# A change to a kernel

A Trainium2 kernel in raw Bass. Each change is traced through the code before it is run; then its result is given, and at the end why.

## The inputs

From the reference program:

~~~python
D_MODEL = 1024
BATCH = 1
SEQ = 512
DEPTH = 2
ROPE_THETA = 500000.0
NORM_EPS = 1e-6
Q_BLOCK = 128
NEG_INF = -1e30
MLA_HEADS = 8
MLA_Q_RANK = 256
MLA_KV_RANK = 128
MLA_NOPE_DIM = 64
MLA_ROPE_DIM = 32
MLA_V_DIM = 64
MLA_QK_DIM = MLA_NOPE_DIM + MLA_ROPE_DIM
NSA_HEADS = 8
NSA_KV_HEADS = 2
NSA_GROUP = NSA_HEADS // NSA_KV_HEADS
NSA_HEAD_DIM = 64
NSA_ROT_DIM = NSA_HEAD_DIM // 4
NSA_BRANCHES = 3
CMP_LEN = 32
CMP_STRIDE = 16
CMP_HIDDEN = 128
SLC_LEN = 64
SLC_TOPK = 16
WINDOW = 512
FORCE_SCORE = 1e6
D_MIX = MLA_HEADS * MLA_V_DIM + NSA_HEADS * NSA_HEAD_DIM
D_FF = 2816
CONV_WIDTH = 3
IN_SPLITS = (MLA_Q_RANK, MLA_KV_RANK, MLA_ROPE_DIM, NSA_HEADS * NSA_HEAD_DIM,
             NSA_BRANCHES * 2 * NSA_KV_HEADS * NSA_HEAD_DIM, NSA_HEADS * NSA_BRANCHES)
IN_COLS = sum(IN_SPLITS)
SPLIT_POINTS = tuple(int(v) for v in np.cumsum(IN_SPLITS)[:-1])
kernel_name = 'hybrid_mla_nsa_convffn'
_drawn_inputs = setup_inputs
def setup_inputs(seed: int = 0) -> dict:
    key = jax.random.key(seed)
    ks = jax.random.split(key, 20)
    def nrm(k, shape, scale):
        return jax.random.normal(k, shape, jnp.float32) * scale
    return {
        'x': nrm(ks[0], (BATCH, SEQ, D_MODEL), 1.0),
        'attn_norm': 1.0 + nrm(ks[1], (DEPTH, D_MODEL), 0.02),
        'w_in': nrm(ks[2], (DEPTH, D_MODEL, IN_COLS), D_MODEL ** -0.5),
        'mla_q_norm': 1.0 + nrm(ks[3], (DEPTH, MLA_Q_RANK), 0.02),
        'mla_kv_norm': 1.0 + nrm(ks[4], (DEPTH, MLA_KV_RANK), 0.02),
        'mla_w_uq': nrm(ks[5], (DEPTH, MLA_Q_RANK, MLA_HEADS * MLA_QK_DIM), MLA_Q_RANK ** -0.5),
        'mla_w_ukv': nrm(ks[6], (DEPTH, MLA_KV_RANK, MLA_HEADS * (MLA_NOPE_DIM + MLA_V_DIM)), MLA_KV_RANK ** -0.5),
        'nsa_gate_bias': nrm(ks[7], (DEPTH, NSA_HEADS * NSA_BRANCHES), 0.02),
        'nsa_cmp_pos': nrm(ks[8], (DEPTH, 2, CMP_LEN, NSA_HEAD_DIM), 0.1),
        'nsa_cmp_w1': nrm(ks[9], (DEPTH, 2, CMP_LEN * NSA_HEAD_DIM, CMP_HIDDEN), (CMP_LEN * NSA_HEAD_DIM) ** -0.5),
        'nsa_cmp_b1': nrm(ks[10], (DEPTH, 2, CMP_HIDDEN), 0.02),
        'nsa_cmp_w2': nrm(ks[11], (DEPTH, 2, CMP_HIDDEN, NSA_HEAD_DIM), CMP_HIDDEN ** -0.5),
        'w_out': nrm(ks[12], (DEPTH, D_MIX, D_MODEL), D_MIX ** -0.5),
        'ffn_norm': 1.0 + nrm(ks[13], (DEPTH, D_MODEL), 0.02),
        'ffn_w_up': nrm(ks[14], (DEPTH, D_MODEL, 2 * D_FF), D_MODEL ** -0.5),
        'ffn_conv_w': nrm(ks[15], (DEPTH, CONV_WIDTH, 2 * D_FF), CONV_WIDTH ** -0.5),
        'ffn_conv_b': nrm(ks[16], (DEPTH, 2 * D_FF), 0.02),
        'ffn_w_down': nrm(ks[17], (DEPTH, D_FF, D_MODEL), D_FF ** -0.5),
        'final_norm': 1.0 + nrm(ks[18], (D_MODEL,), 0.02),
    }
def setup_inputs(seed=0):
    import zlib
    import numpy as np
    out = dict(_drawn_inputs(seed))
    spreads = {}
    factors = {'attn_norm': 6.397,
     'mla_q_norm': 8.0,
     'mla_kv_norm': 8.0,
     'nsa_gate_bias': 8.0,
     'nsa_cmp_b1': 8.0,
     'ffn_conv_b': 2.718,
     'final_norm': 8.37,
     'ffn_norm': 3.126}
    for name, (base, spread) in spreads.items():
        noise = np.random.default_rng([zlib.crc32(name.encode()), seed]).standard_normal(out[name].shape)
        drawn = base * np.exp(spread * noise) if base else spread * noise
        out[name] = __import__('jax').numpy.asarray(drawn.astype(out[name].dtype))
    for name, factor in factors.items():
        out[name] = (out[name] * factor).astype(out[name].dtype)
    return out
~~~

## The kernel

This version passes the check below. Parts that the changes do not touch are left out, as marked.

~~~python
from contextlib import ExitStack
import numpy as np
import concourse.bass as bass
from concourse import mybir
F32 = mybir.dt.float32
F32R = mybir.dt.float32r
BF16 = mybir.dt.bfloat16
ALU = mybir.AluOpType
ACT = mybir.ActivationFunctionType
AX = mybir.AxisListType.X
P = 128
D = 1024
S = 512
L = 2
T = S // P
# ... lines 16 to 19 left out
H = 8
QR, KVR, ROPE, NOPE, VD = 256, 128, 32, 64, 64
QK = NOPE + ROPE
HD = 64
ROT = HD // 4
G = 2
BR = 3
GROUP = H // G
CLEN, CSTRIDE, CHID = 32, 16, 128
NC = (S - CLEN) // CSTRIDE + 1
NCP = NC + 1
DFF = 2816
FT = DFF // P
TAPS = 3
COL_Q = QR + KVR + ROPE
COL_KV = COL_Q + H * HD
COL_GATE = COL_KV + BR * 2 * G * HD
COLS = COL_GATE + H * BR
# ... lines 38 to 40 left out
MT = CLEN * HD // P
LAT = 3
KP_LAST = (1, 2, 3, 0)
CMP_COLS = 2 * NCP
U_MLA = (H // 2) * T
U_NSA = H * T
U = U_MLA + U_NSA
# ... lines 48 to 52 left out
C_TAP, C_CB = 0, TAPS * 2 * FT
C_POS = C_CB + 2 * FT
C_B1 = C_POS + 2 * MT
C_END = C_B1 + 2
# ... lines 57 to 63 left out
POS_DOWN = POS_UP + 2 * FT
POS_END = POS_DOWN + FT
PERIOD = -(-POS_END // SLOTS) * SLOTS
DOWN_TURNS = FT // SLOTS - 2
# ... lines 68 to 70 left out
SPLIT_POS = [p for p in RAW_POS if not POS_CMP <= p < POS_CMP + 4]
MLA_POS = [POS_UKV, POS_UQ, POS_UQ + 1]
USED_POS = [p for p in SPLIT_POS if p not in MLA_POS]
CMP_POS = list(range(POS_CMP, POS_CMP + 4))
LOADS_PER_SLOT = [sum(p % SLOTS == s for p in RAW_POS) for s in range(SLOTS)]
# ... lines 76 to 84 stand in the diff
    "hi_done": len(SPLIT_POS), "lo_done": len(SPLIT_POS), "split_used": len(USED_POS), "cmp_used": 4,
    "win_acc": CH * (T - 1), "pj_act": CH * T // 2, "pj_dve": CH * T // 2,
    "lat_sq": 1, "lat_ready": 1, "kpe_ready": 1, "lat_tp": 4, "cols_tp": 1, "lat_hi": 4,
    "lat_lo": 3, "kpe_lo": 1, "cols_ready": 1,
    "q_roped": 1, "k_roped": 1, "gate_in": 1, "gate_exp": 1, "gates_ready": 1,
    "v_acc": T, "v_ready": T, "qk_acc": 2 * H, "qf_done": H, "qh_done": H, "kh_done": H, "q_ready": H, "kl_done": H,
# ... lines 91 to 98 stand in the diff
}
CREDIT = {"x_done": T, "hn_done": 1, "lo_done": SLOTS, "split_used": SLOTS}
def at(s, l, n):
    return l * PER_LAYER[s.name] + (n + CREDIT.get(s.name, 0))
def nth(positions, pos):
# ... lines 104 to 112 left out
def rope_tables(dim):
    inv = (np.float32(THETA) ** (-np.arange(0, dim, 2, dtype=np.float32) / np.float32(dim))).astype(np.float32)
    ang = np.arange(S, dtype=np.float32)[:, None] * inv[None, :]
    return np.cos(ang).astype(np.float32), np.sin(ang).astype(np.float32)
def shape_constants():
    c, s = rope_tables(ROT)
    nsa = np.concatenate([c, c, -s, s], 1)
    c, s = rope_tables(ROPE)
    mla = np.concatenate([c, c, -s, s], 1)
    rope = np.concatenate([nsa, mla], 1).reshape(T, P, 2 * (ROT + ROPE)).transpose(1, 0, 2)
    table = np.concatenate([np.ones((NOPE, S)), np.concatenate([c, c], 1).T, np.concatenate([-s, s], 1).T], 0)
    table = table * QK ** -0.5
    q = np.arange(P)
    causal = np.where(q[None, :] <= q[:, None], 0.0, NEG)
    end = np.arange(NCP) * CSTRIDE + CLEN - 1
    pos = np.arange(T)[None, :, None] * P + q[:, None, None]
    cmask = np.where((end[None, None, :] <= pos) & (np.arange(NCP) < NC), 0.0, NEG)
    rowok = (pos[:, :, 0] >= CLEN - 1) * 1.0
    f = lambda a: np.ascontiguousarray(a, dtype=np.float32)
    return {"c_rope": f(rope), "c_table": f(table), "c_causal": f(causal), "c_ident": f(np.eye(P)),
            "c_cmask": f(cmask), "c_rowok": f(rowok)}
class Steps:
    def __init__(self, per_layer):
        self.per_layer, self.base, self.n = per_layer, 0, 0
    def layer(self, l):
        self.base, self.n = l * self.per_layer, 0
    def end_layer(self, name):
        assert self.n == self.per_layer, (name, self.n)
    def next(self):
        self.n += 1
        return self.base + self.n
    def loop(self, j, per_turn):
        self.outer = (self.base, self.n)
        self.base, self.n = self.base + self.n + j * per_turn, 0
    def end_loop(self, turns, per_turn):
        assert self.n == per_turn, ("turn", self.n)
        self.base, self.n = self.outer[0], self.outer[1] + turns * per_turn
def hybrid_layers(nc, a, out):
    with ExitStack() as ctx:
        def sb(name, shape, dt=F32, scope=ctx):
            return scope.enter_context(nc.sbuf_tensor(name, shape, dt))
# ... lines 154 to 180 left out
        rowok = sb("rowok", [P, T])
        cols = sb("cols", [P, C_END])
        lat_g = sb("lat_g", [P, QR + KVR])
        gate_b = sb("gate_b", [P, H * BR])
# ... lines 185 to 197 left out
        gate_e = sb("gate_e", [P, T, H * BR])
        gates = sb("gates", [P, T, H * BR])
        hid = sb("hid", [P, 2, G, NCP])
        hid_b = sb("hid_b", [P, 2])
        v_cmp = sb("v_cmp", [P, G, HD])
        cstat = sb("cstat", [P, 3, T, H])
        tmp_pool = sb("tmp_pool", [P, 2, H, ROT])
# ... lines 205 to 210 left out
        vm = sb("vm", [P, T, H * VD], F32, attn)
        attn.close()
        ffn = ExitStack()
        g_all = sb("g_all", [P, FT, S], F32, ffn)
# ... lines 215 to 219 left out
        pts = [probs_t, probs_t1]
        rows = probs_t[:, :, :].rearrange("p a (b c) -> p (a b) c", c=P)
        hn = probs[:, 0:2, :, :].rearrange("p s a n -> p s (a n)")
        norm_g = probs[:, 2, :, :].rearrange("p a n -> p (a n)")
        KCZ = 2 * P - NCP
# ... lines 225 to 231 stand in the diff
        def sem(name):
            return ctx.enter_context(nc.semaphore(name))
        x_done = sem("x_done")
        sd_done = sem("sd_done")
        hn_done = sem("hn_done")
# ... lines 237 to 278 left out
        it_act = sem("it_act")
        k_twice = sem("k_twice")
        it_dve = sem("it_dve")
        pos_ready = sem("pos_ready")
# ... lines 283 to 289 stand in the diff
        kvc_ready = sem("kvc_ready")
        cs_acc = sem("cs_acc")
# ... lines 292 to 299 stand in the diff
        t0_done = sem("t0_done")
        conv_done = sem("conv_done")
        silu_done = sem("silu_done")
        g_done = sem("g_done")
# ... lines 304 to 316 left out
        act_chain = ctx.enter_context(nc.semaphore("act_chain"))
        dve_chain = ctx.enter_context(nc.semaphore("dve_chain"))
        pool_chain = ctx.enter_context(nc.semaphore("pool_chain"))
        def settle(eng):
            eng.sem_inc(settled, 1)
        block = ctx.enter_context(nc.Block())
        consts = [(causal, "c_causal"), (table, "c_table"), (rope, "c_rope"),
                  (cmask, "c_cmask"), (rowok, "c_rowok")]
        SMALL = 9
        def wslot(buf, pos, shape):
            n = int(np.prod(shape))
# ... lines 328 to 385 left out
        def landed(l, pos, turns=0):
            return (l * LOADS_PER_SLOT[pos % SLOTS] + slot_loads(pos) + turns) * 16
        def split(l, pos, turn=0):
            return at(lo_done, l, nth(SPLIT_POS, pos) + turn)
        def used(l, pos, turn=0):
            return at(split_used, l, nth(USED_POS, pos) + turn)
        def pieces_map(pos):
            if POS_UQ <= pos < POS_UQ + 2:
                d = lambda b: b[:, pos % SLOTS, :].rearrange("p (h c) -> p h c", h=H)
                r = lambda b: b[:, pos % SLOTS, 0:H * QK].rearrange("p (h c) -> p h c", h=H)
# ... lines 396 to 399 left out
            whole = lambda b: b[:, pos % SLOTS, 0:n].unsqueeze(1)
            return [(whole, whole, (0, n), (0, n))]
        def split_hi(act, l, pos, turn=0, turns=0):
            act.wait_ge(raw_loaded[(pos) % SLOTS], landed(l, pos, turns))
            back, prev = split_before_in_slot(pos)
            if prev in MLA_POS:
                act.wait_ge(qk_acc, at(qk_acc, l, 2 * H))
# ... lines 407 to 411 left out
        def split_lo(dve, l, pos, turn=0):
            dve.wait_ge(hi_done, at(hi_done, l, nth(SPLIT_POS, pos) + turn))
            for d, r, (d0, d1), (r0, r1) in pieces_map(pos):
                last = nc.vector.tensor_tensor(d(w_lo)[:, :, d0:d1], r(raw)[:, :, r0:r1],
                                               d(w_hi)[:, :, d0:d1].bitcast(F32), ALU.subtract)
# ... lines 417 to 420 left out
        def unit(u):
            if u < U_MLA:
                return MLA_ORDER[u % T], u // T
            return NSA_ORDER[u % T], H // 2 + (u - U_MLA) // T // 2
        def score_banks(u):
            n = (unit(u)[0] + 1) * P
            if u >= U_MLA and 2 * n <= S:
                return ps[:, 2 * (u % 2), 0:2 * n].rearrange("p (a n) -> p a n", a=2)
# ... lines 429 to 435 stand in the diff
                s = rope[:, t, ROT:2 * ROT].rearrange("p (a b) -> p a b", a=2).unsqueeze(1)\
                    .broadcast_to([P, heads, 2, ROT // 2])
                m0, m1 = tmp_pool[:, 0, 0:heads, :], tmp_pool[:, 1, 0:heads, :]
                tt(m0, v, c, ALU.mult)
                swapped = v.rearrange("p h (a b) -> p h a b", a=2)[:, :, ::-1, :]
                tt(m1.rearrange("p h (a b) -> p h a b", a=2), swapped, s, ALU.mult).then_inc(pool_chain, 1)
                pool.wait_ge(pool_chain, ch.next())
                return tt(v, m0, m1, ALU.add)
            with pool.Fori(0, L) as l:
                ch.layer(l)
                pool.wait_ge(hn_done, at(hn_done, l, 0))
                settle(pool)
                pool.dma_start(norm_g[:, :], a["attn_norm"][bass.ds(l, 1), :].broadcast_to([P, D])).then_inc(g_loaded, 16)
                pool.wait_ge(x_done, at(x_done, l, 1 - T))
                settle(pool)
                bd = lambda v, n: v.broadcast_to([P, n])
# ... lines 452 to 454 left out
                pool.dma_start(gate_b[:, :], bd(a["nsa_gate_bias"][bass.ds(l, 1), :], H * BR)).then_inc(small_loaded, 16)
# ... lines 456 to 458 left out
                pool.dma_start(rows[0:2 * FT, 0:TAPS, :], a["ffn_conv_w"][bass.ds(l, 1), :, :]
                               .rearrange("o a (f p) -> f (o a) p", p=P)).then_inc(small_loaded, 16)
                pool.dma_start(rows[0:2 * FT, TAPS, :], a["ffn_conv_b"][bass.ds(l, 1), :]
# ... lines 462 to 469 left out
                tt(gate_e[:, :, :], proj[:, :, COL_GATE:COLS],
                   gate_b[:, :].unsqueeze(1).broadcast_to([P, T, H * BR]), ALU.add).then_inc(gate_in, 1)
                for t in range(T):
                    last = rotate(t, proj[:, t, COL_Q:COL_KV].rearrange("p (h d) -> p h d", h=H)[:, :, 0:ROT], H)
                    last.then_inc(pool_chain, 1)
                    pool.wait_ge(pool_chain, ch.next())
                pool.sem_inc(q_roped, 1)
                for t in range(T):
                    for b in range(BR):
                        c0 = COL_KV + b * 2 * G * HD
                        last = rotate(t, proj[:, t, c0:c0 + G * HD].rearrange("p (h d) -> p h d", h=G)[:, :, 0:ROT], G)
                        last.then_inc(pool_chain, 1)
                        pool.wait_ge(pool_chain, ch.next())
                pool.sem_inc(k_roped, 1)
                for kv in range(2):
# ... lines 485 to 496 stand in the diff
                        own, other = halves(e)
# ... lines 498 to 503 stand in the diff
                ch.end_layer("pool")
            pool.wait_ge(hn_done, at(hn_done, L, 0))
            pool.dma_start(norm_g[:, :], a["final_norm"].rearrange("(o d) -> o d", o=1).broadcast_to([P, D]))\
                .then_inc(g_loaded, 16)
        @block.scalar
        def _(act):
# ... lines 510 to 512 left out
            ch = Steps(2 * T + 1)
            activate = nc.scalar.activation
            def norm_stats(l, w, t):
                act.wait_ge(x_done, at(x_done, l, w * T + t + 1 - T))
                activate(ps[:, 2 * t:2 * t + 2, :], x[:, t, :].rearrange("p (a n) -> p a n", a=2), ACT.Square,
                                 scale=D ** -0.5, accum_out=ms[:, t:t + 1]).then_inc(act_chain, 1)
                act.wait_ge(act_chain, ch.next())
                activate(sd[:, t:t + 1], ms[:, t:t + 1], ACT.Sqrt, bias=eps[:, :]).then_inc(sd_done, 1)
            def norm_hi(l, w, t):
                for b in range(2):
                    act.wait_ge(tp_done, at(tp_done, l, 2 * (w * T + t) + b + 1))
                    activate(ht_hi[:, 4 * b:4 * b + 4, t * P:(t + 1) * P],
# ... lines 525 to 527 left out
            with act.Fori(0, L) as l:
                ch.layer(l)
# ... lines 530 to 541 left out
                def evac_chunk(c):
                    for t in range(0, T, 2):
                        act.wait_ge(win_acc, at(win_acc, l, c * (T - 1) + t + 1))
                        activate(proj[:, t, c * CW:(c + 1) * CW], ps[:, 4 * (c % 2) + t, 0:CW], ACT.Copy)\
# ... lines 546 to 559 left out
                act.wait_ge(act_chain, ch.next())
                activate(lat_sd[:, :], lat_ms[:, :], ACT.Sqrt, bias=eps[:, :]).then_inc(lat_sq, 1)
# ... lines 562 to 567 left out
                for n in range(3):
                    act.wait_ge(lat_tp, at(lat_tp, l, n + 1))
                    activate(ht_hi[:, LAT + n, :], ps[:, n, :], ACT.Copy).then_inc(lat_hi, 1)
# ... lines 571 to 576 left out
                def q_hi(n):
                    act.wait_ge(qf_done, at(qf_done, l, n + 1))
                    activate(qs[:, 2 * (n % 4), :], qf[:, :], ACT.Copy).then_inc(qh_done, 1)
                def k_hi(n, bank):
                    act.wait_ge(qk_acc, at(qk_acc, l, 2 * n + 2))
                    i = 2 * (n % 4)
                    activate(ks[0:NOPE, i, :], ps[0:NOPE, bank, :], ACT.Copy).then_inc(kh_done, 1)
# ... lines 584 to 586 left out
                for n in range(T):
                    t = T - 1 - n
                    act.wait_ge(v_acc, at(v_acc, l, n + 1))
                    activate(vm[:, t, :], ps[:, 4 + t, :], ACT.Copy).then_inc(v_ready, 1)
                def exps(u):
# ... lines 592 to 597 left out
                    for s in range(2):
                        last = activate(probs[:, u % 3, s, 0:n], sc[:, s, :], ACT.Exp,
                                        bias=nmax[:, u % 4, s:s + 1], accum_out=rsum[:, u % 4, s:s + 1])
                    last.then_inc(exp_done, 1)
                def evac_pt(u):
# ... lines 603 to 607 left out
                    activate(pts[u % 2][:, :, 0:n], ps[:, 4:6, 0:n], ACT.Copy).then_inc(pt_done, 1)
                def evac_out(pair, bank):
                    done = T * (pair + 1) if pair < H // 2 else U_MLA + 2 * T * (pair - H // 2 + 1)
                    act.wait_ge(pv_done, at(pv_done, l, done))
                    activate(ht_hi[:, pair, :], ps[:, bank, :], ACT.Copy).then_inc(oh_done, 1)
                def item_hi(n):
                    kind, i = ITEMS[n]
                    act.wait_ge(it_tp, at(it_tp, l, n + 1))
                    for e in range(2):
                        own = halves(e)[0]
                        if kind == "k":
                            ins = activate(ks[own, 2 * (2 * i + e), :], ps[own, 7, :], ACT.Copy)
                        elif kind == "q":
                            ins = activate(qs[own, 2 * i + e, :], ps[own, 7, :], ACT.Copy, scale=HD ** -0.5)
                        else:
                            tok = ps[own, 7, :].rearrange("p (c m two) -> p two m c", two=2, m=MT // 2)
                            for part in range(2):
                                ins = activate(kst[i][0:HD, part * MT // 2:(part + 1) * MT // 2, e * NC:(e + 1) * NC],
                                               tok[:, 0, :, part:part + NC], ACT.Copy)
                    ins.then_inc(it_act, 1)
                for s in range(U + LAG):
                    early = s % T in (PT_FIRST_MLA if s < U_MLA else PT_FIRST_NSA)
# ... lines 630 to 639 left out
                    if s == 2:
                        act.wait_ge(gate_in, at(gate_in, l, 1))
                        activate(gates[:, :, :], gate_e[:, :, :], ACT.Exp, scale=-1.0).then_inc(gate_exp, 1)
                    if LAG <= s < U_MLA + LAG and (s - LAG) % T == T - 1:
                        evac_out((s - LAG) // T, 6)
                    if s - LAG >= U_MLA and (s - LAG - U_MLA) % (2 * T) == 2 * T - 1:
                        pair = (s - LAG - U_MLA) // (2 * T)
                        evac_out(H // 2 + pair, 6 + pair % 2)
                    if not early and 0 <= s - 2 < U:
                        evac_pt(s - 2)
                    if s in ITEM_STEP:
                        item_hi(ITEM_STEP.index(s))
                    if s in HID_STEP:
# ... lines 653 to 666 stand in the diff
                        activate(kc_hi[:, :, :], ps[:, 7, S - G * NCP:S].rearrange("p (g c) -> p g c", g=G), ACT.Copy)\
                            .then_inc(kch_done, 1)
                    if s in CS_STEP:
# ... lines 670 to 676 stand in the diff
                        g = PC_STEP.index(s)
                        act.wait_ge(pc_tp, at(pc_tp, l, g + 1))
                        activate(pct[:, g, :], ps[:, 7, :], ACT.Copy).then_inc(pct_ready, 1)
                    if s == U_MLA + 4 * T:
                        split_hi(act, l, POS_WOUT)
# ... lines 682 to 695 left out
                def up_tail(f, fl, pos_turn):
                    for uv in range(2):
                        act.wait_ge(split_used, used(l, POS_UP + 2 * fl + uv, pos_turn))
                        tap = cols[:, bass.ds(C_TAP + 2 * 2 * FT + f + uv * FT, 1)]
                        bias = cols[:, bass.ds(C_CB + f + uv * FT, 1)]
                        activate(conv[:, fl, uv, :], ps[:, 4 * fl + uv, :], ACT.Identity, bias=bias, scale=tap)\
                            .then_inc(t0_done, 1)
                    act.wait_ge(conv_done, at(conv_done, l, pos_turn // 2 + fl + 1))
                    activate(silu[:, fl, :], conv[:, fl, 0, :], ACT.Silu).then_inc(silu_done, 1)
                with act.Fori(0, FT // 2 - 1) as j:
# ... lines 706 to 710 left out
                def g_split_hi(k, n, turn=0):
                    act.wait_ge(g_done, at(g_done, l, min(n + 1, FT) + turn))
                    if n >= 2:
                        act.wait_ge(split_used, used(l, POS_DOWN + n - 2, turn))
                    activate(g_hi[:, n % 2, :].unsqueeze(1), g_all[:, bass.ds(k, 1), :], ACT.Copy)\
# ... lines 716 to 718 left out
                for e in range(2):
                    up_tail(FT - 2 + e, e, 2 * (FT - 2))
# ... lines 721 to 729 left out
                for n in range(SLOTS * (DOWN_TURNS + 1), FT - 2):
                    g_split_hi(n + 2, n + 2)
                    if n + SLOTS < FT:
                        split_hi(act, l, POS_DOWN + n + SLOTS)
                ch.end_layer("act")
            for t in range(T):
                act.wait_ge(x_done, at(x_done, L, t + 1 - T))
                ins = activate(ps[:, 2 * t:2 * t + 2, :], x[:, t, :].rearrange("p (a n) -> p a n", a=2), ACT.Square,
                               scale=D ** -0.5, accum_out=ms[:, t:t + 1])
                ins.then_inc(act_chain, 1)
                act.wait_ge(act_chain, L * ch.per_layer + t + 1)
                activate(sd[:, t:t + 1], ms[:, t:t + 1], ACT.Sqrt, bias=eps[:, :]).then_inc(sd_done, 1)
        @block.vector
        def _(dve):
# ... lines 744 to 750 stand in the diff
            v.memset(eps[:, :], EPS).then_inc(const_ready, 1)
            dve.wait_ge(ident_loaded, 16)
            v.tensor_copy(ident_b[:, :], ident[:, :]).then_inc(const_ready, 1)
            def norm_rows(l, w, t, final=False):
                dve.wait_ge(sd_done, at(sd_done, l, w * T + t + 1))
                v.reciprocal(rstd[:, t:t + 1], sd[:, t:t + 1]).then_inc(dve_chain, 1)
                dve.wait_ge(dve_chain, ch.next())
# ... lines 758 to 764 left out
                stt(out=hn[:, t % 2, :], in0=x[:, t, :], scalar=rstd[:, t:t + 1], in1=norm_g[:, :], op0=ALU.mult,
                    op1=ALU.mult).then_inc(hn_done, 1)
            def norm_lo(l, w, t):
                for b in range(2):
                    dve.wait_ge(hh_done, at(hh_done, l, 2 * (w * T + t) + b + 1))
                    r = (slice(None), slice(4 * b, 4 * b + 4), slice(t * P, (t + 1) * P))
                    tt(ht_lo[r], ps[:, 2 * t + b, :].rearrange("p (k n) -> p k n", k=4), ht_hi[r].bitcast(F32),
                       ALU.subtract).then_inc(hl_done, 1)
            def add_x(l, w, t):
# ... lines 774 to 778 left out
                tt(xt, xt, ps[:, 2 * t:2 * t + 2, :], ALU.add).then_inc(x_done, 1)
            with dve.Fori(0, L) as l:
                ch.layer(l)
# ... lines 782 to 815 left out
                tt(kpe_t[:, 1, :, :].rearrange("p t (a b) -> p t a b", a=2),
                           kp.rearrange("p t (a b) -> p t a b", a=2)[:, :, ::-1, :], rs, ALU.mult).then_inc(dve_chain, 1)
                dve.wait_ge(dve_chain, ch.next())
                twice = lambda n: kpe_t[:, n, :, :].unsqueeze(2).broadcast_to([P, T, 2, ROPE])
                tt(kpe_r[:, :, :, :], twice(0), twice(1), ALU.add).then_inc(kpe_ready, 1)
                dve.wait_ge(lat_sq, at(lat_sq, l, 1))
                v.reciprocal(lat_rstd[:, :], lat_sd[:, :]).then_inc(dve_chain, 1)
                dve.wait_ge(dve_chain, ch.next())
# ... lines 824 to 833 left out
                v.tensor_copy(cols[:, :], ps[:, 4, 0:C_END]).then_inc(cols_ready, 1)
# ... lines 835 to 849 left out
                def q_rows(n, bank):
# ... lines 851 to 853 left out
                    tt(qf[:, :], ps[:, bank, :], table[:, :], ALU.mult).then_inc(qf_done, 1)
                def q_lo(n):
                    dve.wait_ge(qh_done, at(qh_done, l, n + 1))
                    i = 2 * (n % 4)
                    tt(qs[:, i + 1, :], qf[:, :], qs[:, i, :].bitcast(F32), ALU.subtract).then_inc(q_ready, 1)
# ... lines 859 to 867 left out
                def row_max(u):
# ... lines 869 to 871 left out
                    v.tensor_reduce(nmax[:, u % 4, :], score_banks(u), AX, ALU.max, negate=True)\
                        .then_inc(max_done, 1)
                def scale_probs(u):
# ... lines 875 to 877 left out
                    v.reciprocal(rinv[:, u % 4, :], rsum[:, u % 4, :]).then_inc(dve_chain, 1)
                    dve.wait_ge(dve_chain, ch.next())
                    r = rinv
                    if u >= U_MLA:
                        h = (u - U_MLA) // T
                        tt(rgate[:, u % 4, :], rinv[:, u % 4, :], gates[:, i, BR * h + 1:BR * h + 3],
                           ALU.mult).then_inc(dve_chain, 1)
                        dve.wait_ge(dve_chain, ch.next())
                        r = rgate
                    for s in range(2):
                        last = v.tensor_scalar(probs[:, u % 3, s, 0:n], probs[:, u % 3, s, 0:n],
                                               r[:, u % 4, s:s + 1], None, ALU.mult)
                    last.then_inc(p_done, 1)
                def out_lo(pair, bank):
                    dve.wait_ge(oh_done, at(oh_done, l, pair + 1))
                    tt(ht_lo[:, pair, :], ps[:, bank, :], ht_hi[:, pair, :].bitcast(F32), ALU.subtract)\
                        .then_inc(ol_done, 1)
                def item_lo(n):
                    kind, i = ITEMS[n]
                    dve.wait_ge(it_act, at(it_act, l, n + 1))
                    for e in range(2):
                        own, other = halves(e)
                        if kind == "k":
                            c = 2 * (2 * i + e)
                            ins = tt(ks[own, c + 1, :], ps[own, 7, :], ks[own, c, :].bitcast(F32), ALU.subtract)
                        elif kind == "q":
                            ins = stt(out=qs[other, 2 * i + e, :], in0=ps[own, 7, :], scalar=HD ** -0.5,
                                      in1=qs[own, 2 * i + e, :].bitcast(F32), op0=ALU.mult, op1=ALU.subtract)
                        else:
                            tok = ps[own, 7, :].rearrange("p (c m two) -> p two m c", two=2, m=MT // 2)
                            for part in range(2):
# ... lines 909 to 917 stand in the diff
                    tt(scp[:, t2, :, :], ps[:, 7, :].rearrange("p (t h c) -> p t h c", t=T // 2, h=H),
# ... lines 919 to 927 stand in the diff
                    dve.wait_ge(dve_chain, ch.next())
                    v.reciprocal(st(2), st(1)).then_inc(dve_chain, 1)
                    dve.wait_ge(dve_chain, ch.next())
# ... lines 931 to 939 stand in the diff
                    if s - 1 in ITEM_STEP:
                        item_lo(ITEM_STEP.index(s - 1))
# ... lines 942 to 948 stand in the diff
                           kc_hi[:, :, :].bitcast(F32), ALU.subtract)
                        v.tensor_copy(v_cmp[:, :, :], ps[:, 7, 0:G * HD].rearrange("p (g c) -> p g c", g=G))\
                            .then_inc(kvc_ready, 1)
                    if s - 1 in BACK_STEP:
                        cs_mask(BACK_STEP.index(s - 1))
                    if 0 <= s - 1 < U:
                        scale_probs(s - 1)
                    if s == CS_MAX_STEP:
                        cs_less_max()
                    if s == CS_SCALE_STEP:
# ... lines 959 to 966 left out
                    if s == 3:
                        dve.wait_ge(gate_exp, at(gate_exp, l, 1))
                        v.tensor_scalar(gates[:, :, :], gates[:, :, :], 1.0, None, ALU.add).then_inc(dve_chain, 1)
                        dve.wait_ge(dve_chain, ch.next())
                        v.reciprocal(gates[:, :, :], gates[:, :, :]).then_inc(gates_ready, 1)
                    if LAG <= s < U_MLA + LAG and (s - LAG) % T == T - 1:
                        out_lo((s - LAG) // T, 6)
                    if s - LAG >= U_MLA and (s - LAG - U_MLA) % (2 * T) == 2 * T - 1:
                        pair = (s - LAG - U_MLA) // (2 * T)
                        out_lo(H // 2 + pair, 6 + pair % 2)
                    if s == U_MLA + 4 * T + 1:
# ... lines 978 to 996 left out
                def up_tail(f, fl, turn):
                    for tap in (1, 0):
# ... lines 999 to 1005 left out
                        if tap == 1:
                            ins.then_inc(dve_chain, 1)
                            dve.wait_ge(dve_chain, ch.next())
# ... lines 1009 to 1011 left out
                    tt(g_all[:, bass.ds(f, 1), :], silu[:, fl, :].unsqueeze(1), conv[:, fl, 1, :].unsqueeze(1),
                       ALU.mult).then_inc(g_done, 1)
# ... lines 1014 to 1020 left out
                def g_split_lo(k, n, turn=0):
                    dve.wait_ge(gh_done, at(gh_done, l, n + 1 + turn))
                    tt(g_lo[:, n % 2, :].unsqueeze(1), g_all[:, bass.ds(k, 1), :],
                       g_hi[:, n % 2, :].unsqueeze(1).bitcast(F32), ALU.subtract).then_inc(gl_done, 1)
# ... lines 1025 to 1048 left out
        def _(pe):
# ... lines 1050 to 1063 left out
            with pe.Fori(0, L) as l:
# ... lines 1065 to 1160 left out
                def scores(u):
# ... lines 1162 to 1173 left out
                    else:
                        h = (u - U_MLA) // T
                        c = 4 * (h // GROUP)
                        if 2 * n <= S:
                            mm(sc, qs[:, h, qt], ks[:, c:c + 4:2, 0:n], start=True, stop=False)
                            mm(sc, qs[:, h, qt], ks[:, c + 1:c + 4:2, 0:n], start=False, stop=False)
                            last = mm(sc[:, :, n - P:n], ident_b[:, :],
                                      causal_b[:, :].unsqueeze(1).broadcast_to([P, 2, P]), start=False, stop=True)
# ... lines 1182 to 1197 left out
                def values(u):
# ... lines 1199 to 1201 left out
                    if u < U_MLA:
# ... lines 1203 to 1209 left out
                    else:
                        h = (u - U_MLA) // T
                        g = h // GROUP
                        r = pair - H // 2
                        if u % T == 0 and h % 2 == 0:
                            if r >= 2:
                                pe.wait_ge(ol_done, at(ol_done, l, pair - 1))
# ... lines 1217 to 1223 stand in the diff
                            return mm(ps[64 * (hh % 2):64 * (hh % 2) + HD, 6 + r % 2, :], v_cmp[m:m + NCP, g, :],
                                      pct[m:m + NCP, g, :], start=False, stop=stop)
                        if closing:
                            if r == 0:
                                pe.wait_ge(pct_ready, at(pct_ready, l, G))
                                settle(pe)
                            compressed(h - 1, True)
                        o = ps[64 * (h % 2):64 * (h % 2) + HD, 6 + r % 2, qt]
                        for s in range(2):
                            c = COL_KV + (s + 1) * 2 * G * HD + G * HD + g * HD
# ... lines 1234 to 1239 left out
                def item(n):
                    kind, i = ITEMS[n]
                    if n >= 1:
                        pe.wait_ge(it_act, at(it_act, l, n))
                        pe.wait_ge(it_dve, at(it_dve, l, n))
                    settle(pe)
                    for t in range(T):
                        if kind == "k":
                            c = [COL_KV + ((1 + e) * 2 * G + i) * HD for e in range(2)]
# ... lines 1249 to 1251 left out
                        else:
                            c = {"c": COL_KV + i * G * HD, "q": COL_Q + i * P}[kind]
                            last = nc.tensor.transpose(ps[:, 7, t * P:(t + 1) * P], proj[:, t, c:c + P], ident[:, :])
                    last.then_inc(it_tp, 1)
                def hidden(kv):
                    for half in range(2):
                        pos = POS_CMP + 2 * kv + half
                        pe.wait_ge(raw_loaded[pos % SLOTS], landed(l, pos))
                        w1 = wslot(raw, pos, [MT // 2, CHID])
                        for m in range(MT // 2):
                            mt = half * MT // 2 + m
                            last = mm(ps[0:CMP_COLS, 7, 0:CHID], kst[kv][:, mt, :], w1[:, m, :],
# ... lines 1264 to 1271 left out
                def scores_back(b):
                    for t in range(2 * b, 2 * b + 2):
                        for g in range(G):
                            c = (t % 2) * G * P + g * P
                            last = nc.tensor.transpose(ps[:, 7, c:c + P], cs_t[g][:, t * P:(t + 1) * P], ident[:, :])
                    last.then_inc(cs_back, 1)
                for s in range(U + LAG):
                    if s < U_MLA and s % T == 0:
                        pe.wait_ge(q_ready, at(q_ready, l, 2 * (s // T) + 2))
                        pe.wait_ge(kl_done, at(kl_done, l, 2 * (s // T) + 2))
                    if s == U_MLA:
                        pe.wait_ge(it_dve, at(it_dve, l, 5))
                        pe.wait_ge(k_twice, at(k_twice, l, 1))
                    if s == U_MLA + GROUP * T:
                        pe.wait_ge(k_twice, at(k_twice, l, 2))
# ... lines 1287 to 1296 left out
                    if s < QK_STEPS:
# ... lines 1298 to 1302 left out
                        else:
                            pe.wait_ge(kl_done, at(kl_done, l, (j - 1) // 2 + 1))
                        if s - 1 in ITEM_STEP:
                            pe.wait_ge(it_dve, at(it_dve, l, ITEM_STEP.index(s - 1) + 1))
# ... lines 1307 to 1313 stand in the diff
                    if 0 <= s - 2 < U:
                        turn(s - 2)
                    if T <= s <= QK_STEPS:
                        n = min(s, QK_STEPS - 1) // 2 + 2
# ... lines 1318 to 1320 left out
                            pe.wait_ge(kl_done, at(kl_done, l, n + 1))
                    if s == ITEM_STEP[0]:
                        pe.wait_ge(q_roped, at(q_roped, l, 1))
                        pe.wait_ge(k_roped, at(k_roped, l, 1))
# ... lines 1325 to 1331 stand in the diff
                    if s in HID_STEP:
                        if s == HID_STEP[0]:
                            pe.wait_ge(it_act, at(it_act, l, 2))
                            pe.wait_ge(it_dve, at(it_dve, l, 2))
                            pe.wait_ge(pos_ready, at(pos_ready, l, 1))
                        settle(pe)
                        hidden(HID_STEP.index(s))
                    if s == HIDT_STEP:
                        pe.wait_ge(hid_out, at(hid_out, l, 2))
                        settle(pe)
                        for kv in range(2):
                            c = kv * CMP_COLS
                            last = nc.tensor.transpose(ps[:, 7, c:c + CMP_COLS], hid_rows[:, kv, :],
                                                       ident[0:CMP_COLS, 0:CMP_COLS])
                        last.then_inc(hid_tp, 1)
                    if s == KVC_STEP:
                        pe.wait_ge(hid_ready, at(hid_ready, l, 1))
                        settle(pe)
                        mm(ps[:, 7, S - G * NCP:S], cmp_w2[:, 0:2, :].rearrange("p a b -> p (a b)"),
                           hid[:, 0, :, :].rearrange("p g c -> p (g c)"), start=True, stop=True)
                        for g in range(G):
                            for m in range(GROUP):
                                last = mm(ps[NCP * m:NCP * (m + 1), 7, g * HD:(g + 1) * HD], hid[:, 1, g, :],
                                          cmp_w2[:, 2, :], start=True, stop=True)
                        last.then_inc(kvc_acc, 1)
                    if s in CS_STEP:
                        g = CS_STEP.index(s)
                        n = sum(t < s for t in ITEM_STEP)
                        pe.wait_ge(it_dve, at(it_dve, l, n))
                        pe.wait_ge(kvc_ready, at(kvc_ready, l, 1))
                        settle(pe)
                        for m in range(GROUP):
                            q, cz = qs[:, g * GROUP + m, :], slice(P - NCP * (m + 1), 2 * P - NCP * (m + 1))
                            mm(ps[:, 7, :], kcz_hi[:, g, cz], q, start=m == 0, stop=False)
                            last = mm(ps[:, 7, :], kcz_lo[:, g, cz], q, start=False, stop=m == GROUP - 1)
                        last.then_inc(cs_acc, 1)
                    if s in BACK_STEP:
                        b = BACK_STEP.index(s)
                        if b == 0:
                            pe.wait_ge(cs_out, at(cs_out, l, G))
                        else:
                            pe.wait_ge(cs_in, at(cs_in, l, 1))
                        scores_back(b)
# ... lines 1375 to 1380 stand in the diff
                        for t in range(T):
                            last = nc.tensor.transpose(ps[:, 7, t * P:(t + 1) * P],
                                                       scp[:, t, g * GROUP:(g + 1) * GROUP, :], ident[:, :])
                        last.then_inc(pc_tp, 1)
                for k in range(KD - SLOTS):
                    pe.wait_ge(lo_done, split(l, POS_WOUT + k))
                    for t in range(2 if k == 0 else 0, T):
                        if k == 0 and t == T - 1:
                            pe.wait_ge(ol_done, at(ol_done, l, H))
# ... lines 1390 to 1420 left out
                with pe.Fori(0, FT // 2 - 1) as j:
# ... lines 1422 to 1432 left out
                for t in (1, 3, 0, 2):
                    if t == 0:
                        pe.wait_ge(g_done, at(g_done, l, FT - 1))
                    if t == 2:
                        pe.wait_ge(g_done, at(g_done, l, FT))
# ... lines 1438 to 1477 left out
~~~

## The check

Each version is built for the chip and then run in the instruction-level simulator with its race detector on. The run must end, and the outputs must be finite and agree with the reference within bounds. A version can fail by a data race, a semaphore race, a deadlock, NaN or inf, wrong values, a read of memory that it has not written, or a refusal by the build. The simulator fills memory that was never written with NaN and refuses most reads of bytes that still belong to an earlier tile. The race detector takes semaphore waits and drains, with what follows from them, as order. Queue order serves between TensorE's matmuls and transposes, except in the row-tile case below; on another engine it does not order a compute instruction's write after an earlier compute instruction's read, whatever the distance. It also counts as data races, when nothing orders them, two engines on one PSUM bank and 32-partition quadrant, reads included; two matmuls from different row tiles of one tiling mode into one bank and quadrant; and two Pool instructions in which different Q7 cores both read or both write the same 16 partitions, the cores being counted from each operand's start partition. A wait on an engine's compute instruction covers its earlier compute instructions. Most reads of SBUF or PSUM bytes last written under another tensor's name are refused, padding included.

## Change 1, to the kernel above

~~~diff
--- before.py
+++ after.py
@@ -76,9 +76,9 @@
 ITEMS = [("c", 0), ("c", 1), ("k", 0), ("q", 0), ("q", 1), ("q", 2), ("q", 3), ("k", 1)]
 NI = len(ITEMS)
 QK_STEPS = U_MLA - T
-ITEM_STEP = [4, 5, 12, 13, 14, 16, 17, 26]
+ITEM_STEP = [4, 5, 12, 13, 14, 16, 17, 22]
 HID_STEP, HIDT_STEP, KVC_STEP = [6, 7], 8, 10
-CS_STEP, BACK_STEP, CS_MAX_STEP, CS_SCALE_STEP, PC_STEP = [15, 18], [19, 20], 21, 22, [24, 25]
+CS_STEP, BACK_STEP, CS_MAX_STEP, CS_SCALE_STEP, PC_STEP = [15, 18], [19, 20], 21, 23, [25, 26]
 PER_LAYER = {
     "x_done": 2 * T, "sd_done": 2 * T, "hn_done": 2 * T, "tp_done": 4 * T, "hh_done": 4 * T,
     "hl_done": 4 * T,
@@ -91,8 +91,8 @@
     "sc_done": U, "max_done": U, "exp_done": U, "p_done": U, "t_done": U, "pt_done": U, "pv_done": U,
     "oh_done": H, "ol_done": H,
     "k_twice": G, "it_tp": NI, "it_act": NI, "it_dve": NI,
-    "pos_ready": 1, "kcz_ready": 1, "hid_out": 2, "hid_tp": 1, "hb_done": 1, "hid_ready": 1, "kvc_acc": 1, "kch_done": 1,
-    "kvc_ready": 1, "cs_acc": G, "cs_out": G, "cs_back": 2, "cs_in": 2,
+    "pos_ready": 1, "kcz_ready": 1, "hid_out": 2, "hid_tp": 1, "hid_in": 1, "gelu_in": 1, "gelu_exp": 1, "hid_ready": 1, "kvc_acc": 1, "kch_done": 1,
+    "kvc_ready": 1, "cs_acc": G, "cs_out": G, "cs_back": 2, "cs_in": 2, "cs_max": 1, "cs_factor": 1,
     "cs_sub": 1, "cs_exp": 1, "pc_done": 1, "pc_tp": G, "pct_ready": G,
     "t0_done": 2 * FT, "conv_done": FT, "silu_done": FT, "g_done": FT,
     "gh_done": FT, "gl_done": FT, "out_acc": 2 * (T - 1),
@@ -225,7 +225,14 @@
         kcz_hi, kcz_lo = [b[:, KD - 2, 0:G * KCZ].rearrange("p (g c) -> p g c", g=G) for b in (ht_hi, ht_lo)]
         kc_hi, kc_lo = [b[:, :, P - NCP:P] for b in (kcz_hi, kcz_lo)]
         hid_rows = kpe_t[0:CMP_COLS, :, :, :].rearrange("p a t n -> p a (t n)")
+        hid_flat = hid[:, :, :, :].rearrange("p a g c -> p (a g c)")
+        gelu_t = tmp_pool[:, :, :, :].rearrange("p a h c -> p (a h c)")[:, 0:2 * G * NCP]
         scp = vm[:, 0:2, :].rearrange("p a (t h c) -> p (a t) h c", t=T // 2, h=H)
+        sc3 = scp.rearrange("p t h c -> p (t h) c")
+        def st(n):
+            return cstat[:, n, :, :].rearrange("p t h -> p (t h)")
+        def wide(n):
+            return st(n).unsqueeze(2).broadcast_to([P, T * H, NCP])
         cs_t = [b[:, MT // 2:MT, :].rearrange("p m c -> p (m c)") for b in kst]
         pct = vm[:, 2:4, :]
         ps = ctx.enter_context(nc.psum_tensor("ps", [P, 8, S], F32))
@@ -283,7 +290,9 @@
         kcz_ready = sem("kcz_ready")
         hid_out = sem("hid_out")
         hid_tp = sem("hid_tp")
-        hb_done = sem("hb_done")
+        hid_in = sem("hid_in")
+        gelu_in = sem("gelu_in")
+        gelu_exp = sem("gelu_exp")
         hid_ready = sem("hid_ready")
         kvc_acc = sem("kvc_acc")
         kch_done = sem("kch_done")
@@ -292,8 +301,10 @@
         cs_out = sem("cs_out")
         cs_back = sem("cs_back")
         cs_in = sem("cs_in")
+        cs_max = sem("cs_max")
         cs_sub = sem("cs_sub")
         cs_exp = sem("cs_exp")
+        cs_factor = sem("cs_factor")
         pc_done = sem("pc_done")
         pc_tp = sem("pc_tp")
         pct_ready = sem("pct_ready")
@@ -429,7 +440,7 @@
             return ps[:, 2 * (u % 2):2 * (u % 2) + 2, 0:n]
         @block.gpsimd
         def _(pool):
-            ch = Steps(2 * (T + T * BR))
+            ch = Steps(2 * (T + T * BR) + 2)
             tt = nc.gpsimd.tensor_tensor
             def rotate(t, v, heads):
                 c = rope[:, t, 0:ROT].unsqueeze(1).broadcast_to([P, heads, ROT])
@@ -485,12 +496,19 @@
                     pos = cols[:, C_POS + kv * MT:C_POS + (kv + 1) * MT].unsqueeze(2).broadcast_to([P, MT, 2])
                     last = nc.gpsimd.tensor_copy(kst[kv][:, :, 2 * NC:CMP_COLS], pos)
                 last.then_inc(pos_ready, 1)
+                pool.wait_ge(hid_in, at(hid_in, l, 1))
+                settle(pool)
+                tt(gelu_t, hid_flat, hid_flat, ALU.mult).then_inc(pool_chain, 1)
+                pool.wait_ge(pool_chain, ch.next())
+                nc.gpsimd.tensor_scalar(gelu_t, gelu_t, 0.044715, 1.0, ALU.mult, ALU.add).then_inc(pool_chain, 1)
+                pool.wait_ge(pool_chain, ch.next())
+                tt(gelu_t, gelu_t, hid_flat, ALU.mult).then_inc(gelu_in, 1)
                 pool.wait_ge(cmp_used, at(cmp_used, l, 4))
                 settle(pool)
                 for b in (kcz_hi, kcz_lo):
                     last = nc.gpsimd.memset(b.bitcast(F32), 0.0)
                 last.then_inc(kcz_ready, 1)
-                for g in range(G):
+                def twice(g):
                     pool.wait_ge(it_dve, at(it_dve, l, ITEMS.index(("k", g)) + 1))
                     settle(pool)
                     for e in range(2):
@@ -498,6 +516,12 @@
                         c = 2 * (2 * g + e)
                         last = nc.gpsimd.tensor_copy(ks[other, c:c + 2, :], ks[own, c:c + 2, :])
                     last.then_inc(k_twice, 1)
+                twice(0)
+                pool.wait_ge(cs_max, at(cs_max, l, 1))
+                tt(sc3, sc3, wide(0), ALU.subtract).then_inc(cs_sub, 1)
+                pool.wait_ge(cs_factor, at(cs_factor, l, 1))
+                tt(sc3, sc3, wide(1), ALU.mult).then_inc(pc_done, 1)
+                twice(1)
                 pool.wait_ge(t_done, at(t_done, l, U))
                 settle(pool)
                 pool.dma_start(norm_g[:, :], a["ffn_norm"][bass.ds(l, 1), :].broadcast_to([P, D])).then_inc(g_loaded, 16)
@@ -653,14 +677,9 @@
                         kv = HID_STEP.index(s)
                         act.wait_ge(cmp_used, at(cmp_used, l, 2 * kv + 2))
                         activate(hid_rows[:, kv, :], ps[0:CMP_COLS, 7, 0:CHID], ACT.Copy).then_inc(hid_out, 1)
-                    if s == HIDT_STEP:
-                        act.wait_ge(hb_done, at(hb_done, l, 1))
-                        for kv in range(2):
-                            c = kv * CMP_COLS
-                            last = activate(hid[:, kv, :, 0:NC],
-                                            ps[:, 7, c:c + G * NC].rearrange("p (g c) -> p g c", g=G),
-                                            ACT.Gelu_apprx_tanh, bias=hid_b[:, kv:kv + 1])
-                        last.then_inc(hid_ready, 1)
+                    if s == HIDT_STEP + 1:
+                        act.wait_ge(gelu_in, at(gelu_in, l, 1))
+                        activate(gelu_t, gelu_t, ACT.Exp, scale=-2.0 * (2.0 / np.pi) ** 0.5).then_inc(gelu_exp, 1)
                     if s == KVC_STEP:
                         act.wait_ge(kvc_acc, at(kvc_acc, l, 1))
                         act.wait_ge(kcz_ready, at(kcz_ready, l, 1))
@@ -670,7 +689,7 @@
                         g = CS_STEP.index(s)
                         act.wait_ge(cs_acc, at(cs_acc, l, g + 1))
                         activate(cs_t[g], ps[:, 7, :], ACT.Copy).then_inc(cs_out, 1)
-                    if s == CS_MAX_STEP:
+                    if s == CS_MAX_STEP + 1:
                         act.wait_ge(cs_sub, at(cs_sub, l, 1))
                         activate(scp, scp, ACT.Exp).then_inc(cs_exp, 1)
                     if s in PC_STEP:
@@ -744,7 +763,7 @@
             ch = Steps(0)
             v = nc.vector
             tt, stt = v.tensor_tensor, v.scalar_tensor_tensor
-            ch.per_layer = 2 * T + 3 + U_MLA + 2 * U_NSA + 5 + FT
+            ch.per_layer = 2 * T + 3 + U_MLA + 2 * U_NSA + 6 + FT
             dve.sem_inc(lo_done, CREDIT["lo_done"])
             dve.sem_inc(hn_done, CREDIT["hn_done"])
             v.memset(hid[:, :, :, :], 0.0).then_inc(const_ready, 1)
@@ -909,9 +928,6 @@
                                 ins = v.tensor_copy(kst[i][HD:P, part * MT // 2:(part + 1) * MT // 2,
                                                            e * NC:(e + 1) * NC], tok[:, 1, :, part:part + NC])
                     ins.then_inc(it_dve, 1)
-                sc3 = scp.rearrange("p t h c -> p (t h) c")
-                st = lambda n: cstat[:, n, :, :].rearrange("p t h -> p (t h)")
-                wide = lambda n: st(n).unsqueeze(2).broadcast_to([P, T * H, NCP])
                 def cs_mask(b):
                     t2 = slice(b * T // 2, (b + 1) * T // 2)
                     dve.wait_ge(cs_back, at(cs_back, l, b + 1))
@@ -919,9 +935,7 @@
                        cmask[:, t2, :].unsqueeze(2).broadcast_to([P, T // 2, H, NCP]), ALU.add).then_inc(cs_in, 1)
                 def cs_less_max():
                     dve.wait_ge(cs_in, at(cs_in, l, 2))
-                    v.tensor_reduce(st(0), sc3, AX, ALU.max).then_inc(dve_chain, 1)
-                    dve.wait_ge(dve_chain, ch.next())
-                    tt(sc3, sc3, wide(0), ALU.subtract).then_inc(cs_sub, 1)
+                    v.tensor_reduce(st(0), sc3, AX, ALU.max).then_inc(cs_max, 1)
                 def cs_scale():
                     dve.wait_ge(cs_exp, at(cs_exp, l, 1))
                     v.tensor_reduce(st(1), sc3, AX, ALU.add).then_inc(dve_chain, 1)
@@ -931,9 +945,7 @@
                     tt(cstat[:, 0, :, :], cstat[:, 2, :, :], gates[:, :, 0:H * BR:BR], ALU.mult).then_inc(dve_chain, 1)
                     dve.wait_ge(dve_chain, ch.next())
                     tt(cstat[:, 1, :, :], cstat[:, 0, :, :],
-                       rowok[:, :].unsqueeze(2).broadcast_to([P, T, H]), ALU.mult).then_inc(dve_chain, 1)
-                    dve.wait_ge(dve_chain, ch.next())
-                    tt(sc3, sc3, wide(1), ALU.mult).then_inc(pc_done, 1)
+                       rowok[:, :].unsqueeze(2).broadcast_to([P, T, H]), ALU.mult).then_inc(cs_factor, 1)
                 for s in range(U + LAG):
                     if s < U:
                         row_max(s)
@@ -942,7 +954,21 @@
                     if s == HIDT_STEP + 1:
                         dve.wait_ge(hid_tp, at(hid_tp, l, 1))
                         pos = ps[:, 7, 0:2 * CMP_COLS].rearrange("p (a c) -> p a c", a=2)[:, :, 2 * NC]
-                        tt(hid_b[:, :], pos, cols[:, C_B1:C_B1 + 2], ALU.add).then_inc(hb_done, 1)
+                        tt(hid_b[:, :], pos, cols[:, C_B1:C_B1 + 2], ALU.add).then_inc(dve_chain, 1)
+                        dve.wait_ge(dve_chain, ch.next())
+                        for kv in range(2):
+                            c = kv * CMP_COLS
+                            last = v.tensor_scalar(hid[:, kv, :, 0:NC],
+                                                   ps[:, 7, c:c + G * NC].rearrange("p (g c) -> p g c", g=G),
+                                                   hid_b[:, kv:kv + 1], None, ALU.add)
+                        last.then_inc(hid_in, 1)
+                    if s == HIDT_STEP + 2:
+                        dve.wait_ge(gelu_exp, at(gelu_exp, l, 1))
+                        v.tensor_scalar(gelu_t, gelu_t, 1.0, None, ALU.add).then_inc(dve_chain, 1)
+                        dve.wait_ge(dve_chain, ch.next())
+                        v.reciprocal(gelu_t, gelu_t).then_inc(dve_chain, 1)
+                        dve.wait_ge(dve_chain, ch.next())
+                        tt(hid_flat, hid_flat, gelu_t, ALU.mult).then_inc(hid_ready, 1)
                     if s == KVC_STEP + 1:
                         dve.wait_ge(kch_done, at(kch_done, l, 1))
                         tt(kc_lo[:, :, :], ps[:, 7, S - G * NCP:S].rearrange("p (g c) -> p g c", g=G),
@@ -1217,7 +1243,7 @@
                             elif r == 0:
                                 pe.wait_ge(ol_done, at(ol_done, l, H // 2))
                             else:
-                                pe.wait_ge(it_dve, at(it_dve, l, NI))
+                                pe.wait_ge(pct_ready, at(pct_ready, l, G))
                         closing = h % 2 == 1 and u % T == T - 1
                         def compressed(hh, stop):
                             m = NCP * (hh % GROUP)
@@ -1307,7 +1333,7 @@
                         if s - 1 in HID_STEP:
                             pe.wait_ge(hid_out, at(hid_out, l, HID_STEP.index(s - 1) + 1))
                         if s - 1 == HIDT_STEP:
-                            pe.wait_ge(hid_ready, at(hid_ready, l, 1))
+                            pe.wait_ge(hid_in, at(hid_in, l, 1))
                         if s - 1 == KVC_STEP:
                             pe.wait_ge(kvc_ready, at(kvc_ready, l, 1))
                         qk_item(j, 7)
@@ -1325,7 +1351,7 @@
                     if s in ITEM_STEP:
                         n = ITEM_STEP.index(s)
                         if n == NI - 1:
-                            pe.wait_ge(pct_ready, at(pct_ready, l, G))
+                            pe.wait_ge(cs_in, at(cs_in, l, 2))
                         if s - 1 in CS_STEP:
                             pe.wait_ge(cs_out, at(cs_out, l, CS_STEP.index(s - 1) + 1))
                         item(n)
@@ -1375,6 +1401,7 @@
                     if s in PC_STEP:
                         g = PC_STEP.index(s)
                         if g == 0:
+                            pe.wait_ge(it_dve, at(it_dve, l, NI))
                             pe.wait_ge(pc_done, at(pc_done, l, 1))
                         else:
                             pe.wait_ge(pct_ready, at(pct_ready, l, g))
~~~

### Trace

1. Hunks in order.
- Steps: the last item moves from 26 to 22, `CS_SCALE_STEP` from 22 to 23, `PC_STEP` from [24, 25] to [25, 26].
- Semaphores: `hb_done` goes; `hid_in`, `gelu_in`, `gelu_exp`, `cs_max` and `cs_factor` come, one per layer.
- Views: `hid_flat`; `gelu_t` over `tmp_pool`; `sc3`, `st` and `wide` move to the outer scope.
- Pool: two more chain steps, the Gelu polynomial, the score subtraction and final scaling, and `twice(0)` and `twice(1)` split around those.
- ACT: Gelu becomes an Exp on `gelu_t`; the score Exp moves to step 22.
- DVE: bias add out of bank 7, sigmoid finish, `cs_max`, `cs_factor`.
- PE: changed waits at values, the shared-bank `qk_item`, item 7 and PC.

2. Sizes. `NC` = (512-32)//16+1 = 31 and `NCP` = 32. `hid_flat` has 2*2*32 = 128 columns. `tmp_pool` holds 2*8*16 = 256, so `[:, 0:2 * G * NCP]` is its first half. `sc3` is [128, 32, 32] and `wide(n)` is [128, T*H = 32, 32]. The shapes agree, and every Pool operand is in SBUF, as the Trainium skill's GPSIMD page requires.

3. Does the Gelu arithmetic hold? Pool forms x², then 0.044715x²+1, then times x. ACT forms exp(-2·sqrt(2/π)·that); DVE adds 1, inverts and multiplies by x. That is x·sigmoid(2z), equal to the tanh form. Are the pad columns written? `v.memset(hid[:, :, :, :], 0.0)` precedes `hid_in` on DVE, and a wait on an engine's compute instruction covers its earlier compute instructions. A zero pad gives 0·0.5 = 0, so it stays zero in layer 1. The values are moderate, so exp does not overflow.

4. Chain counts. Pool: `rotate` plus its trailing wait take two per call, 2*(4+12) = 32, and Gelu adds two, matching `+ 2`. DVE: removed are one in `cs_less_max` and one before the final multiply; added are `hid_b`, the add of 1 and the reciprocal. The net is +1, and 5 becomes 6.

5. Races on `gelu_t` and `hid`. The last rotate is waited on through `pool_chain` before Gelu writes `tmp_pool`. DVE rewrites `hid` after `gelu_exp`, which follows `gelu_in`, the last Pool read. The next layer's rotates come after Pool has waited for `cs_max`, a later DVE instruction than the last read of `gelu_t`. These close.

6. Bank 7 at steps 8 to 10. PE transposes at 8. DVE at 9 reads the bank into `hid_b` and `hid`, then raises `hid_in`. PE's step 9 `qk_item(j, 7)` now waits for `hid_in`, after both reads. KVC at 10 waits for `hid_ready`, from DVE step 10, whose `gelu_exp` needs only ACT step 9, `gelu_in` and `hid_in`. No cycle appears in the printed lines.

7. Scores. `cs_mask` runs at DVE 20 and 21 and `cs_less_max` at 21, raising `cs_max`. Pool subtracts and raises `cs_sub`; ACT runs Exp at 22; `cs_scale` at 23 waits for `cs_exp`. The overwrite of `cstat[:, 0]` follows `cs_exp`, hence Pool's read of `wide(0)`. Pool's final multiply waits for `cs_factor`, which covers the write of `cstat[:, 1]`. Data order is sound.

8. Bank 7 at steps 22 to 26. Item 7 at PE 22 waits for `cs_in` 2, so DVE has finished reading. PC at 25 waits for `it_dve` NI, and `item_lo` itself waits for `it_act`, so both readers are done. This closes.

9. Pool neighbours: Q7 cores. A full-height instruction starts at partition 0, so core 4 has partitions 64-79. In `twice`, `ks[other, c:c + 2, :]` covers a half; the copy whose output starts at 64 puts core 0 on 64-79. The Trainium skill's GPSIMD page states that consecutive Pool instructions are no barrier between the cores, and the check counts different cores writing the same 16 partitions as a race. Each new pair therefore needs an order.

10. Pair one: `twice(0)` and then the subtraction, behind `pool.wait_ge(cs_max, ...)`. PE at s == `U_MLA` = 16 waits for `k_twice` 1; `row_max(16)` needs those scores, and DVE step 21 comes later. So `cs_max` implies that `twice(0)` is complete. Likewise the `kcz` memsets precede `twice(0)` through `kcz_ready`, ACT 10, `kch_done`, DVE 11, and `it_dve` 3 at step 13.

11. Pair two: `tt(sc3, sc3, wide(1), ALU.mult).then_inc(pc_done, 1)` and then `twice(1)`. The only wait between is `pool.wait_ge(it_dve, at(it_dve, l, ITEMS.index(("k", g)) + 1))`, value 8 in layer 0. When is 8 raised? Item 7 is at step 22, so DVE runs `item_lo` under `s - 1 in ITEM_STEP` at s = 23. That is printed before `if s == CS_SCALE_STEP`, also s = 23. So `it_dve` 8 is raised before DVE even issues the instruction that raises `cs_factor`. When Pool passes `cs_factor`, `it_dve` 8 is already met, and it says nothing about completion of the multiply.

12. Does `settle(pool)` close this? It is `eng.sem_inc(settled, 1)`, an increment and not a wait or drain; the rotate code puts a chain wait before `pool.sem_inc(q_roped, 1)`, in keeping with that. No wait for `pc_done` or `pool_chain` stands on Pool between the multiply and `twice(1)`. So the multiply writes partitions 64-79 through core 4 while the copy with output start 64 writes them through core 0, unordered. The bytes differ (`vm` against `ks`), but the rule speaks of partitions and counts reads too. The copy with input start 64 conflicts likewise on reads. In the old placement the multiply was on DVE, and Pool had no full-height instruction here.

13. The remaining place: `compressed(h - 1, True)` for r == 0 waits for both `pct_ready` at u = 23, that is s = 23 + `LAG`. PC now ends at 26. If `LAG` were 3 and values preceded PC within a step, PE would wait on its own later transposes. The value of `LAG` and the call of `values` are left out, so this stays open. The new `pct_ready` wait for r = 1 falls at s = 24 + `LAG`, one step after PC's last if `LAG` is 3.

14. Weighing. Arithmetic, counts and data order hold. The unordered Pool pair at about step 23 exists on every schedule, because its only wait was satisfied beforehand. The possible hang is later and rests on unseen lines. The forecast is a data race between the `pc_done` multiply and the copies in `twice(1)`. The main doubt is whether the detector asks for shared bytes.

Verdict before the run: it fails with a data race (chance of passing: 17 in 100).

### Result

The version produced NaN or inf.

~~~text
NonfiniteError: dt.float32@tmp_pool_set:[[256, 128], [1, 128]]_acted has 887 nonfinite elements, 5.413818359375%
~~~

## Trying a fix

The message names the Exp output in `tmp_pool`, viewed as `gelu_t`: 887 of 128 x 128 = 16384 elements, 5.41 percent. Exp gets -1.596·z, where z = x + 0.044715x³. At x = -10, z is -54.7 and the exponent 87.3; slightly below that, fp32 overflows near 88.7. The `attn_norm` factor 6.397 gives x a spread of about 6.4, so some 5 percent lie there. Replacing the bounded activation by an explicit Exp set this off. A repair must bound the exponent without changing Gelu. Clamping x at -9 in the instruction that adds `hid_b` needs no extra step: the exponent becomes 66.4 and Gelu about -1e-28. Steps 11 and 12 also show the final multiply unordered before `twice(1)`; a wait for `pc_done` supplies that order.

~~~diff
--- before.py
+++ after.py
@@ -522,4 +522,5 @@
                 pool.wait_ge(cs_factor, at(cs_factor, l, 1))
                 tt(sc3, sc3, wide(1), ALU.mult).then_inc(pc_done, 1)
+                pool.wait_ge(pc_done, at(pc_done, l, 1))
                 twice(1)
                 pool.wait_ge(t_done, at(t_done, l, U))
@@ -961,5 +962,5 @@
                             last = v.tensor_scalar(hid[:, kv, :, 0:NC],
                                                    ps[:, 7, c:c + G * NC].rearrange("p (g c) -> p g c", g=G),
-                                                   hid_b[:, kv:kv + 1], None, ALU.add)
+                                                   hid_b[:, kv:kv + 1], -9.0, ALU.add, ALU.max)
                         last.then_inc(hid_in, 1)
                     if s == HIDT_STEP + 2:
~~~

The clamp bounds every Exp result below about 1e29, keeps the inverse finite and leaves the zero pads alone. It adds no instruction, so the chain counts stand. The Pool wait is on its own completed multiply and orders the two core layouts. The remaining risk is a hang: if `LAG` is 3, values of unit 23 at step 26 waits for `pct_ready` before PC's second transposes at step 26. That left-out value keeps the chance moderate. Chance of passing: 58 in 100.

The patched version passed the check.

The run confirms that with x held at -9 or above no nonfinite value remains and the outputs agree; it was not run on a chip. The clamp cures the overflow and gives up nothing of the change. The `pc_done` wait orders the pair from steps 11 and 12, at the price of any overlap between the multiply and `twice(1)`, but no run tested that hunk alone. The forecast's hang did not occur.

## Why change 1 failed

Rule, from the message: the simulator rejects a nonfinite result of an activation, as of this Exp, even in an intermediate buffer, whatever later steps would make of it.

Before the change `ACT.Gelu_apprx_tanh` went straight into `hid`, so no exponential belonging to this Gelu was written to memory. Gelu itself is not bounded, as the text of the fix called it; it is only never larger in size than its input.

On a chip (not run), inf + 1, reciprocal, times x would give zero if reciprocal of inf is 0; no run here shows whether it is.

The trace in hindsight. Step 3 failed: "The values are moderate, so exp does not overflow." No input scale was consulted, though the factor on `attn_norm`, the `nsa_cmp_w1` scale and the cube in the polynomial were all printed or derivable. The identity with tanh Gelu was right, but only in exact arithmetic.

Step 14 repeated the error in "Arithmetic, counts and data order hold." Steps 9 to 12 found the Pool pair, and step 14 ranked it first. The Exp sits at ACT step 9, long before the multiply at about step 23, so it is met first on any schedule. That pair is likely a real fault: the failing run stopped on the Exp and does not show it, and the patched version orders it, so no run tested it unordered.

The possible hang left open in step 13 is not borne out: the patched version leaves those PE waits and `PC_STEP` alone, and it passed.

To carry over. When a built-in activation is replaced by an explicit exponential, compute the largest exponent from the printed input scales, polynomial terms included, and compare it with about 88.7 for fp32; a finite final limit does not excuse an infinite intermediate under this check.
